# A change to a kernel

A Trainium2 kernel in raw Bass. Each change is traced through the code before it is run; then its result is given, and at the end why.

## The inputs

From the reference program:

~~~python
D_MODEL = 2048
BATCH = 1
SEQ = 256
DEPTH = 1
DEC_BATCH = 8
DEC_SEQ = 16
PAST_LEN = 128
CHUNK = 64
HEAD_DIM = 128
FOX_HEADS = 8
FOX_WIDTH = FOX_HEADS * HEAD_DIM
GDN_HEADS = 8
GDN_DK = 128
GDN_DV = 128
GDN_QK_WIDTH = GDN_HEADS * GDN_DK
GDN_V_WIDTH = GDN_HEADS * GDN_DV
GDN_CONV_CH = 2 * GDN_QK_WIDTH + GDN_V_WIDTH
CONV_W = 4
MIX_WIDTH = FOX_WIDTH + GDN_V_WIDTH
IN_SPLITS = (FOX_WIDTH, FOX_WIDTH, FOX_WIDTH, FOX_HEADS,
             GDN_QK_WIDTH, GDN_QK_WIDTH, GDN_V_WIDTH, GDN_HEADS, GDN_HEADS, GDN_V_WIDTH)
IN_COLS = sum(IN_SPLITS)
QBLK = 128
D_FF = ((8 * D_MODEL + 3 * 256 - 1) // (3 * 256)) * 256
DEEPNORM_ALPHA = (2 * DEPTH) ** 0.25
DEEPNORM_BETA = (8 * DEPTH) ** -0.25
FGATE_BIAS_MEAN = 2.0
DT_MIN = 0.001
DT_MAX = 0.1
LN_EPS = 1e-5
RMS_EPS = 1e-6
L2_EPS = 1e-6
kernel_name = 'hybrid_fox_gdn_streaming_encoder_step'
~~~

The reference program's inputs, by name, type and shape:

~~~text
x_prompt: float32 [1, 256, 2048]
x_sample: float32 [8, 16, 2048]
cache_fox_k: float32 [1, 8, 128, 8, 128]
cache_fox_v: float32 [1, 8, 128, 8, 128]
cache_fox_logf: float32 [1, 8, 128, 8]
state_gdn: float32 [1, 8, 8, 128, 128]
state_gdn_conv: float32 [1, 8, 3, 3072]
ln_in_g: float32 [2048]
ln_in_b: float32 [2048]
w_in: float32 [1, 2048, 7192]
fox_f_bias: float32 [1, 8]
fox_norm_w: float32 [1, 128]
gdn_conv_w: float32 [1, 4, 3072]
gdn_a_log: float32 [1, 8]
gdn_dt_bias: float32 [1, 8]
gdn_norm_w: float32 [1, 128]
w_out: float32 [1, 2048, 2048]
ln_mix_g: float32 [1, 2048]
ln_mix_b: float32 [1, 2048]
ffn_w_gate: float32 [1, 2048, 5632]
ffn_w_up: float32 [1, 2048, 5632]
ffn_w_down: float32 [1, 5632, 2048]
ln_ffn_g: float32 [1, 2048]
ln_ffn_b: float32 [1, 2048]
~~~

## The kernel

This version passes the check below. Parts that the changes do not touch are left out, as marked.

~~~python
from contextlib import ExitStack
import numpy as np
import concourse.bass as bass
from concourse import mybir
F32 = mybir.dt.float32
F32R = mybir.dt.float32r
I32 = mybir.dt.int32
ALU = mybir.AluOpType
ACT = mybir.ActivationFunctionType
AX = mybir.AxisListType.X
P = 128
D = 2048
TT = 3
TOK = TT * P
HEADS = 8
HD = 128
NB = 8
NQ = 16
# ... lines 19 to 27 left out
TAP = 4
# ... lines 29 to 72 left out
C_ID, C_ONE, C_LP, C_LS, C_UP, C_US = (P * n for n in range(6))
C_MP = 6 * P
C_MS = C_MP + 2 * P
C_LV = C_MS + 2 * P
# ... lines 77 to 93 stand in the diff
EARLY_TURN_AT = 8
OUT_STORE_AT = 26
GDN_KIND = (1, 0, 2)
LEVEL_AT = (0, 17, 20, 23, 27, 31, 34)
LEVELS_DONE = 37
# ... lines 99 to 125 left out
def encoder_layer(nc, x_prompt, x_sample, cache_k, cache_v, cache_logf, state_gdn, state_conv, ln_in_g, ln_in_b,
# ... lines 127 to 132 left out
    def sem(name):
        if name not in sems:
            sems[name] = top.enter_context(nc.semaphore(name))
        return sems[name]
# ... lines 137 to 142 left out
        return sem(next(name for name, steps in GATE_STEPS.items() if step in steps))
    def gate_count(step):
        return next(steps.index(step) + 1 for steps in GATE_STEPS.values() if step in steps)
    def pool_wait(pool, event, value):
        pool.wait_ge(event, value)
        pool.sem_inc(sem("pool_waited"), 1)
    def sb(ctx, name, shape, dt=F32):
        return ctx.enter_context(nc.sbuf_tensor(name, shape, dt))
    with top:
# ... lines 152 to 159 left out
        bank = [top.enter_context(nc.psum_tensor(f"bank{n}", [P, 512], F32)) for n in range(8)]
        ident, ones = cn[:, C_ID:C_ID + P], cn[:, C_ONE:C_ONE + P]
# ... lines 162 to 168 left out
        nwf = sb(top, "nwf", [P, 1])
# ... lines 170 to 172 left out
        def loads(sp, g, slot, parts, first=False):
# ... lines 174 to 199 left out
        def split_act(act, g0, n, i=0, per=0, width=CW):
# ... lines 201 to 204 left out
            nc.scalar.activation(w_hi[:, g % RING, 0:width], raw[:, g % RAW, 0:width], ACT.Copy).then_inc(sem("w_high"), 1)
        def split_dve(dve, g0, n, i=0, per=0, width=CW):
            g = g0 + n
            dve.wait_ge(sem("w_high"), g + per * i + 1)
            nc.vector.tensor_tensor(w_lo[:, g % RING, 0:width], raw[:, g % RAW, 0:width],
                                    w_hi[:, g % RING, 0:width], ALU.subtract).then_inc(sem("w_split"), 1)
        def keep_act(act, g, kept):
            act.wait_ge(sem(f"w_loaded{g % RAW}"), landed(g, 0, 0, 0))
            nc.scalar.activation(kept_hi[:, kept, :], raw[:, g % RAW, :], ACT.Copy).then_inc(sem("w_high"), 1)
# ... lines 214 to 258 left out
        def wait_acc(eng, name, block, t, g_end):
            if t < TT - 1:
                eng.wait_ge(sem(name + "_done"), (TT - 1) * block + t + 1)
            else:
                eng.wait_ge(sem("w_used"), g_end)
# ... lines 264 to 279 left out
        def link(dve, ins):
            chain[0] += 1
            ins.then_inc(sem("dve_chain"), 1)
# ... lines 283 to 327 left out
        def ln_val_act(act, norm, k, xt, gbc):
# ... lines 329 to 331 left out
            nc.scalar.activation(xt[:, k % 2, :], bank[6 + k % 2][:, 0:TOK], ACT.Identity,
                                 scale=gbc[:, 0, k:k + 1], bias=gbc[:, 1, k:k + 1]).then_inc(sem("n_val"), 1)
# ... lines 334 to 357 left out
        def early_val_act(act, t, xt, gbc):
            act.wait_ge(sem("n_ps"), KD + t + 1)
            for k in range(EARLY):
                nc.scalar.activation(xt[:, t, k * P:(k + 1) * P], EARLY_BANK[t][:, k * P:(k + 1) * P], ACT.Identity,
                                     scale=gbc[:, 0, k:k + 1], bias=gbc[:, 1, k:k + 1]).then_inc(sem("n_val"), 1)
# ... lines 363 to 370 left out
        def load_gb(eng, gb, g, b):
            eng.dma_start(gb[0], g.partition_broadcast(P)).then_inc(sem("gb_in"), 16)
            eng.dma_start(gb[1], b.partition_broadcast(P)).then_inc(sem("gb_in"), 16)
# ... lines 374 to 391 left out
        with mid:
            mixF_hi = sb(mid, "mixF_hi", [P, HEADS, TOK], F32R)
            mixF_lo = sb(mid, "mixF_lo", [P, HEADS, TOK], F32R)
            with ExitStack() as entry:
                gb0w = sb(entry, "gb0w", [P, 2, D])
            mixG_hi = sb(mid, "mixG_hi", [P, HEADS, TOK], F32R)
            mixG_lo = sb(mid, "mixG_lo", [P, HEADS, TOK], F32R)
# ... lines 399 to 413 left out
            nwg2 = sb(mid, "nwg2", [P, 1])
            gbuf = sb(mid, "gbuf", [P, TT, CW])
            with ExitStack() as ctx:
# ... lines 417 to 438 left out
                def start_pool(pool):
                    pool.dma_start(ident, const_in[:, C_ID:C_ID + P]).then_inc(sem("consts"), 16)
# ... lines 441 to 454 left out
                    pool.dma_start(nwf[:], fox_norm_w.rearrange("a p -> p a")).then_inc(sem("small"), 16)
# ... lines 456 to 503 left out
                def start_pe(pe):
                    def turns():
# ... lines 506 to 517 left out
                    nc.tensor.transpose(bank[5][:, 0:2 * KD], lnrows[:], ident[0:2 * KD, 0:2 * KD])\
                        .then_inc(sem("gb0_ps"), 1)
                    pe.wait_ge(sem("x_in2_0"), 16)
                    for _ in range(WARM_IN):
                        nc.tensor.matmul(bank[4][:, 0:P], ident, ident, start=True, stop=True)
                    ln_turn_pe(pe, 0, 0), ln_turn_pe(pe, 0, 1)
                    gemm(pe, G_FOX, NP_IN, aT_hi, aT_lo, 0, GATES, ACC, "acc", 0, first=True, between=Course(turns()),
                         ready=lambda n: pe.wait_ge(sem("n_low"), n + 1))
            b3, b4, b5, b6, b7 = bank[3:8]
# ... lines 527 to 532 stand in the diff
                return x.rearrange("p (a x) -> p a x", a=2)[:, :, 0:P].rearrange("p a (j x) -> p a j x", j=4)[:, :, :, 0:NQ]
            def of_parity(ps):
# ... lines 535 to 537 left out
            def per_token(x, h, n=TT):
                return x[:, 0:n, bass.ds(h, 1)].broadcast_to([P, n, HD])
            with ExitStack() as ctx:
# ... lines 541 to 543 left out
                qkT = work_a[:, NB * HD:NB * HD + 2 * TOK].rearrange("p (a c) -> p a c", a=2)
# ... lines 545 to 549 left out
                sc = sb(ctx, "sc", [P, TT, 2 * P])
                nmax = sb(ctx, "nmax", [P, TT])
                den = sb(ctx, "den", [P, TT])
# ... lines 553 to 558 stand in the diff
                gbias = sb(ctx, "gbias", [P, 24])
                alog = sb(ctx, "alog", [P, HEADS])
# ... lines 561 to 574 left out
                def gates_pe(pe):
# ... lines 576 to 580 left out
                    def sums(col, pairs):
                        for j, (l, r) in enumerate(pairs):
                            ins = nc.tensor.matmul(sums_ps[:, col:col + r.free_size()], l, r,
# ... lines 584 to 596 left out
                def gates_act(act):
# ... lines 598 to 600 left out
                    nc.scalar.activation(mag[:], mag[:], ACT.Exp, scale=-1.0).then_inc(gate_event("emag"), 1)
                    act.wait_ge(gate_event("emag"), gate_count("emag"))
                    nc.scalar.activation(mag[:], mag[:], ACT.Ln, bias=1.0).then_inc(gate_event("lnmag"), 1)
                def beta_act(act):
                    nc.scalar.activation(beta[:], gate[:, :, 16:24], ACT.Tanh, scale=0.5).then_inc(gate_event("tanhb"), 1)
# ... lines 606 to 654 left out
                def fox_pe(pe, h, first=False):
                    later = FIRST_LATER if first else 0
                    def W(name):
                        pe.wait_ge(sem(name), h + 1)
# ... lines 659 to 673 left out
                    if first:
# ... lines 675 to 680 left out
                        nc.tensor.transpose(b5[0:ROWS, 0:P], neg[:], ident).then_inc(sem("f_neg_ps"), 1)
# ... lines 682 to 699 left out
                    nc.tensor.transpose(b7[:, 0:P], sc[:, 2, 0:P], ident).then_inc(sem("f_pT_ps1"), 1)
# ... lines 701 to 703 left out
                    nc.tensor.matmul(b5[:, 0:P], pT[:, 0, :], v[:, 0, :], start=True, stop=True)
                    nc.tensor.matmul(b5[:, P:2 * P], pT[:, 1, :], v[:, 0, :], start=True, stop=False)
                    nc.tensor.matmul(b5[:, P:2 * P], pT[:, 2, :], v[:, 1, :], start=False, stop=True)
                    nc.tensor.matmul(b5[:, 2 * P:3 * P], pT[:, 3, :], v[:, 2, :], start=True, stop=False)
                    W("f_pT1")
                    pe.wait_ge(sem("vc_in"), 16 * (h + 1))
                    for a, j, c in pairs():
# ... lines 711 to 723 stand in the diff
                        act.wait_ge(sem(name), h + 1)
                    if first:
# ... lines 726 to 729 left out
                    nc.scalar.activation(qT, b3[:, 0:TOK], ACT.Copy, scale=SCALE)
                    act.wait_ge(sem("zeros"), 1)
                    nc.scalar.activation(by_parity(qm[:]), of_parity(b3[:, 2 * P:TOK]), ACT.Copy, scale=SCALE)\
                        .then_inc(sem("f_qT"), 1)
                    if first:
                        yield 6
                        beta_act(act)
                        yield 9
                        decays_act(act)
# ... lines 739 to 744 stand in the diff
                        last = nc.scalar.activation(sc[:, t, 0:w], sc[:, t, 0:w], ACT.Exp, bias=nmax[:, t:t + 1],
                                                    accum_out=den[:, t:t + 1])
                    last.then_inc(sem("f_p"), 1)
# ... lines 748 to 754 stand in the diff
                def fox_dve(dve, h, first=False):
                    later = FIRST_LATER if first else 0
                    def W(name):
                        dve.wait_ge(sem(name), h + 1)
                    own = [0]
                    def after(ins):
                        own[0] += 1
                        ins.then_inc(sem("f_own"), 1)
                        dve.wait_ge(sem("f_own"), F_OWN * h + own[0])
# ... lines 764 to 775 left out
                    nc.vector.tensor_copy(kT, b4[:, 0:TOK]).then_inc(sem("f_kT"), 1)
# ... lines 777 to 782 left out
                    if first:
# ... lines 784 to 792 left out
                        last.then_inc(sem("f_neg"), 1)
                        yield 12
# ... lines 795 to 800 stand in the diff
                    nc.vector.tensor_tensor(fb[:, 1:5, :], key_rows, tiles(cn[:, C_MP:C_MP + 4 * P], 4),
                                            ALU.add).then_inc(sem("f_fb"), 1)
                    yield 10 + later
                    W("f_sp_ps"), W("f_fb")
                    nc.vector.scalar_tensor_tensor(
                        out=sc[:, 1, :], in0=b3[:, 0:2 * P], scalar=cfox[:, 1, bass.ds(h, 1)],
                        in1=fb[:, 1:3, :].rearrange("p a c -> p (a c)"), op0=ALU.add, op1=ALU.add)
                    nc.vector.scalar_tensor_tensor(
                        out=sc[:, 0, 0:P], in0=b3[:, 2 * P:3 * P], scalar=cfox[:, 0, bass.ds(h, 1)],
# ... lines 810 to 835 left out
                    after(last)
                    for t in range(TT):
                        last = nc.vector.scalar_tensor_tensor(
                            out=sc[:, t, 0:HD], in0=fo[:, t, :], scalar=1.0, in1=fo[:, t, :], op0=ALU.mult,
                            op1=ALU.mult, accum_out=fss[:, t:t + 1])
                    after(last)
                    after(nc.vector.tensor_scalar(fss[:], fss[:], 1.0 / HD, 1e-6, ALU.mult, ALU.add))
                    yield 32 + later
# ... lines 844 to 851 stand in the diff
                        in1=mixF_hi[:, bass.ds(h, 1), :], op0=ALU.mult, op1=ALU.subtract).then_inc(sem("f_mix"), 1)
                    assert own[0] == F_OWN
                def first_evac(act, t):
                    wait_acc(act, "acc", 0, t, G_FOX + NP_IN)
                    nc.scalar.activation(fbuf[:, t, :], bank[t][:, 0:3 * HD], ACT.Copy)
                    nc.scalar.activation(gate[:, t, :], bank[t][:, 3 * HD:GATES], ACT.Copy).then_inc(sem("acc_free"), 1)
                def fox_evac(act, h, t):
                    wait_acc(act, "acc", h, t, G_FOX + NP_IN * (h + 1))
                    nc.scalar.activation(fbuf[:, t, :], bank[t][:, 0:3 * HD], ACT.Copy)\
                        .then_inc(sem("acc_free"), 1)
                def gdn_evac(act, h, t):
                    wait_acc(act, "acc", HEADS + h, t, G_GDN + NP_IN * (h + 1))
                    nc.scalar.activation(gbuf[:, t, :], bank[t][:, :], ACT.Copy).then_inc(sem("acc_free"), 1)
# ... lines 865 to 874 stand in the diff
                def fox_pool(pool):
                    def load_cache(dst, src, h, name):
                        pool.dma_start(dst[:], src[0, :, :, bass.ds(h, 1), :].rearrange("b t o d -> t b (o d)"))\
                            .then_inc(sem(name), 16)
                    def load_keys(h):
                        for j in range(HD // SQUARE):
                            pool.dma_start(
                                kc[SQUARE * j:SQUARE * (j + 1), :, :].rearrange("p b (i q) -> p b i q", q=SQUARE),
                                cache_k[0, :, :, bass.ds(h, 1), SQUARE * j:SQUARE * (j + 1)]
                                .rearrange("b (i p) o q -> p b i (o q)", p=SQUARE)).then_inc(sem("kc_in"), 16)
# ... lines 885 to 948 left out
            with ExitStack() as ctx:
                early = sb(ctx, "early", [P, 3 * SEG * (NQ + 3)])
                ext = early[:].rearrange("p (a s q) -> p a s q", a=3, s=SEG)
                A, B = (early[:, n * TOK:(n + 1) * TOK].rearrange("p (t c) -> p t c", t=TT) for n in range(2))
# ... lines 953 to 956 left out
                R, vn, nv = (work_a[:, (3 + n) * TOK:(4 + n) * TOK].rearrange("p (t c) -> p t c", t=TT)
# ... lines 958 to 961 left out
                go = dec
# ... lines 963 to 990 left out
                def tl(x, t, c=P):
                    return x[:, t * c:(t + 1) * c]
                def last_head(h):
                    return isinstance(h, int)
# ... lines 995 to 998 left out
                def turn_bank(h):
                    return b6 if last_head(h) else b3
                def gdn_pe(pe, h):
                    def W(name):
                        pe.wait_ge(sem(name), h + 1)
                    def L(name, n, per_head):
                        pe.wait_ge(sem(name), per_head * h + n)
                    yield 2
                    pe.wait_ge(sem("acc_free"), TT * (HEADS + h + 1))
                    for p, a in enumerate(GDN_KIND):
# ... lines 1009 to 1021 stand in the diff
                    for t in range(TT):
# ... lines 1023 to 1025 left out
                    L("g_cv", 2, 3)
                    for t in range(TT):
                        last = nc.tensor.transpose(tl(b5, t), tl(gqT, t), ident)
                    last.then_inc(sem("g_tok_ps"), 1)
                    for n in range(1, LEVELS):
# ... lines 1031 to 1042 left out
                        if 1 << n > SQUARE:
                            nc.tensor.transpose(tl(b5, 1), U[:, 0, :], ident).then_inc(sem("g_Ta_ps"), 1)
# ... lines 1045 to 1116 left out
                    nc.tensor.matmul(tl(b3, 1), qkdT[:, 1, :], vn[:, 1, :], start=True, stop=True)\
                        .then_inc(sem("g_o_ps"), 1)
                    nc.tensor.matmul(b4[:, 0:P], ke[:, 1, :], vn[:, 1, :], start=True, stop=True)\
                        .then_inc(sem("g_S2_ps"), 1)
                    if last_head(h):
                        W("g_S2_ps")
                    else:
# ... lines 1124 to 1134 stand in the diff
                    def L(name, n, per_head):
                        act.wait_ge(sem(name), per_head * h + n)
                    yield 2
                    for p, a in enumerate(GDN_KIND):
                        yield 2 + p
                        L("g_raw_ps", p + 1, 3)
                        nc.scalar.activation(ext[:, a, :, 3:], cvb[p][:, 0:TOK].rearrange("p (s q) -> p s q", q=NQ),
                                             ACT.Copy).then_inc(sem("g_ext"), 1)
                        nc.scalar.activation(cv[:, a, :], cvb[p][:, 0:TOK], ACT.Copy,
                                             scale=cw[:, bass.ds((TAP - 1) * 24 + a * 8 + h, 1)])\
# ... lines 1145 to 1162 left out
                    for t in range(TT):
                        last = nc.scalar.activation(ke[:, t, :], tl(b6, t), ACT.Copy, scale=eR[:, t, bass.ds(h, 1)])
                    last.then_inc(sem("g_ke"), 1)
                    for t in range(TT):
                        last = nc.scalar.activation(decT[:, t, :], tl(grow, t), ACT.Relu, bias=Gc[:, t, bass.ds(h, 1)])
                    last.then_inc(sem("g_fall"), 1)
# ... lines 1169 to 1174 stand in the diff
                    tanh(2)
                    yield LEVEL_AT[5]
                    L("g_tok_ps", 3, 3), L("g_nrs", ROOT_STEPS, ROOT_STEPS)
                    for t in range(TT):
                        last = nc.scalar.activation(nv[:, t, :], tl(b3, t), ACT.Copy, scale=nrs[:, t:t + 1])
# ... lines 1180 to 1182 left out
                    nc.scalar.activation(T[:, 0, :], tl(b5, 1), ACT.Copy).then_inc(sem("g_Ta"), 1)
                    W("g_Tb_ps")
                    nc.scalar.activation(T[:, 1, :], b7[:, 0:P], ACT.Copy).then_inc(sem("g_Tb"), 1)
                    def decays(streams):
                        for b in streams:
                            last = nc.scalar.activation(S[:, b, :], S[:, b, :], ACT.Copy,
                                                        scale=eL[:, 2 + b, bass.ds(h, 1)])
                        return last
                    yield LEVELS_DONE - 2
                    W("g_ks_ps")
                    decays(range(2))
                    nc.scalar.activation(zg[:], gbuf[:, :, 3 * HD:], ACT.Tanh, scale=0.5).then_inc(sem("g_thz"), 1)
                    yield LEVELS_DONE + 1
                    W("g_S1_ps")
                    nc.scalar.activation(S1[:], b4[:, 0:P], ACT.Copy).then_inc(sem("g_S1"), 1)
# ... lines 1198 to 1207 stand in the diff
                        dve.wait_ge(sem(name), h + 1)
                    def L(name, n, per_head):
                        dve.wait_ge(sem(name), per_head * h + n)
                    own = [0]
                    def after(ins):
                        own[0] += 1
                        ins.then_inc(sem("g_own"), 1)
                        L("g_own", own[0], G_OWN)
                    def col(x, t):
                        return x[:, t, bass.ds(h, 1)]
                    def conv(p, taps):
# ... lines 1219 to 1221 left out
                        for r in taps:
                            w = cw[:, bass.ds(r * 24 + a * 8 + h, 1)]
                            ins = V.scalar_tensor_tensor(out=out, in0=ext[:, a, :, r:r + NQ], scalar=w, in1=out,
                                                         op0=ALU.mult, op1=ALU.add)
                            if r < TAP - 2:
                                after(ins)
                            else:
                                ins.then_inc(sem("g_sum"), 1)
                    def silu(p):
                        a = GDN_KIND[p]
                        L("g_th", p + 1, 3)
                        V.scalar_tensor_tensor(out=cv[:, a, :], in0=cvb[p][:, 0:TOK], scalar=1.0, in1=cv[:, a, :],
                                               op0=ALU.add, op1=ALU.mult).then_inc(sem("g_cv"), 1)
                    yield 2
                    dve.wait_ge(sem("g_rows_in"), 16 * (h + 1))
                    for t in range(TT):
                        m = C_MP if t < 2 else C_MS
                        ins = V.scalar_tensor_tensor(out=dec[:, t, :], in0=tl(grow, t), scalar=col(Gc, t),
                                                     in1=cn[:, m + P:m + 2 * P], op0=ALU.add, op1=ALU.add)
                    ins.then_inc(sem("g_decin"), 1)
# ... lines 1242 to 1255 left out
                    for t in range(TT):
                        ins = V.scalar_tensor_tensor(out=A[:, t, :], in0=tl(b4, t), scalar=gkr[:, 0, t:t + 1],
                                                     in1=dec[:, t, :], op0=ALU.mult, op1=ALU.mult)
                    after(ins)
                    after(V.tensor_tensor(B, A, lv[0].unsqueeze(1).broadcast_to([P, TT, P]), ALU.mult))
                    V.tensor_tensor(T[:], ident.unsqueeze(1).broadcast_to([P, TT, P]), B, ALU.subtract)\
                        .then_inc(sem("g_T1"), 1)
                    W("g_T1")
                    V.transpose(U[:, 0, :], T[:, 0, :]).then_inc(sem("g_Ua"), 1)
# ... lines 1265 to 1270 stand in the diff
                        L("g_Zb_ps", n, LEVELS - 1)
                        V.tensor_tensor(Z[:, 1:m, :], tiles(b6[:, P:m * P], m - 1),
                                        lv[n].unsqueeze(1).broadcast_to([P, m - 1, P]), ALU.mult)\
# ... lines 1274 to 1277 left out
                        L("g_UZa_ps", n, LEVELS - 1), L("g_Ua", n, LEVELS)
                        V.tensor_tensor(U[:, 0, :], U[:, 0, :], tl(b5, 0), ALU.subtract).then_inc(sem("g_Ua"), 1)
# ... lines 1280 to 1282 left out
                        if 2 << n <= SQUARE:
                            m = n_tiles(n + 1)
                            L("g_Ua", n + 1, LEVELS)
                            V.transpose(T[:, 0, :], U[:, 0, :]).then_inc(sem("g_Ta"), 1)
                            L("g_Ub", n + 1, LEVELS)
                            V.transpose(T[:, 1:m, :], U[:, 1:m, :]).then_inc(sem("g_Tb"), 1)
# ... lines 1289 to 1294 left out
                        if n == 5:
                            W("g_qk_ps")
                            W("g_decTm")
                            V.tensor_tensor(qkdT[:], tiles(b4[:, P:4 * P]), decT[:], ALU.mult).then_inc(sem("g_qkdT"), 1)
# ... lines 1299 to 1305 left out
                            V.scalar_tensor_tensor(out=R[:, 2, :], in0=tl(b3, 1), scalar=gkp[:, 1:2],
                                                   in1=R[:, 2, :], op0=ALU.mult, op1=ALU.add).then_inc(sem("g_R2"), 1)
                            V.stream_shuffle(oq[:, 2, :], dec[:, 2, :], half_swap).then_inc(sem("g_oq2"), 1)
                    yield LEVELS_DONE
                    W("g_v2_ps")
                    V.tensor_copy(vn[:, 2, :], tl(b3, 0)).then_inc(sem("g_v2"), 1)
                    W("g_v0_ps")
                    V.tensor_copy(vn[:, 0, :], tl(b6, 0)).then_inc(sem("g_v0"), 1)
# ... lines 1314 to 1317 left out
                    V.tensor_scalar(oq[:, 1, :], b5[:, P:2 * P], col(eG, 1), None, ALU.mult).then_inc(sem("g_R1"), 1)
                    yield LEVELS_DONE + 4
                    W("g_v1_ps")
                    V.tensor_copy(vn[:, 1, :], tl(b6, 0)).then_inc(sem("g_v1"), 1)
# ... lines 1322 to 1333 left out
                    for t in range(TT):
                        ins = V.scalar_tensor_tensor(out=R[:, t, :], in0=go[:, t, :], scalar=1.0, in1=go[:, t, :],
                                                     op0=ALU.mult, op1=ALU.mult, accum_out=gss[:, t:t + 1])
                    after(ins)
                    after(V.scalar_tensor_tensor(out=gss[:], in0=gss[:], scalar=1.0 / HD, in1=floor[:], op0=ALU.mult,
                                                 op1=ALU.add))
                    rsqrt(grs[:], gss[:], pol[:], after)
                    L("g_zg", 2, 2)
# ... lines 1342 to 1348 stand in the diff
                        W("g_Ss_ps"), W("g_Sdec")
                    else:
                        W("g_Ss_ps"), W("g_Sdec")
                        prompt_state()
                    for j, (bk, c) in enumerate(stream_banks(h)):
# ... lines 1354 to 1364 stand in the diff
                def gdn_pool(pool, h):
                    G = nc.gpsimd
                    def W(name):
                        pool_wait(pool, sem(name), h + 1)
# ... lines 1369 to 1389 left out
                    pool_wait(pool, sem("g_cv"), 3 * h + 1)
# ... lines 1391 to 1394 left out
                    pool_wait(pool, sem("g_cv"), 3 * h + 2)
# ... lines 1396 to 1406 left out
                    def root(ins):
                        steps[0] += 1
                        ins.then_inc(sem("g_nrs"), 1)
                        pool_wait(pool, sem("g_nrs"), ROOT_STEPS * h + steps[0])
                    pool_wait(pool, sem("g_own"), G_OWN * h + G_NSS)
# ... lines 1412 to 1432 left out
                def load_state(eng, h):
                    eng.dma_start(S[:], state_gdn[0, :, bass.ds(h, 1)].rearrange("b o k v -> k b (o v)"))\
                        .then_inc(sem("g_S_in"), 16)
                def store_state(eng, h):
                    eng.wait_ge(sem("g_state"), h + 2)
                    eng.dma_start(o_sp[0, 0, bass.ds(h, 1)].rearrange("o k v -> (o k) v"), S1[:])\
                        .then_inc(sem("g_S_out"), 16)
# ... lines 1440 to 1450 stand in the diff
                    for n in range(RAW + A_DVE, NP_IN):
                        loads(sp, G_GDN + NP_IN + n, n % RAW, gdn_parts(1, n, n % RAW))
# ... lines 1453 to 1465 left out
                def gdn_stage_pool(pool):
# ... lines 1467 to 1469 left out
                    pool_wait(pool, sem("f_mix"), HEADS)
# ... lines 1471 to 1488 left out
                OUT_BANKS = (("acc", ACC, 2 * HEADS), ("accb", (b3, b4, b7), 0))
                def out_evac(dve, c, t):
                    name, banks, blk = OUT_BANKS[c % 2]
# ... lines 1492 to 1495 left out
                    xs = x_res[:, t, bass.ds(c * CW, CW)]
                    nc.vector.scalar_tensor_tensor(out=xs, in0=xs, scalar=ALPHA, in1=banks[t][:, :], op0=ALU.mult,
                                                   op1=ALU.add).then_inc(sem(name + "_free"), 1)
                def out_stats(dve, c, t):
                    name, banks, blk = OUT_BANKS[c % 2]
                    dve.wait_ge(sem(name + "_free"), TT * (blk + c // 2) + t + 1)
# ... lines 1502 to 1508 stand in the diff
                        nc.vector.tensor_scalar(eGm[:, a, :], eGs[:], parity[:, 1 - a:2 - a], None, ALU.mult)
# ... lines 1510 to 1527 left out
                def gdn_stage_pe(pe):
# ... lines 1529 to 1532 left out
                    def product(c, k, t):
                        n = OUT_AT[c, k]
                        g, kept = G_OUT + n, OUT_STREAM[n][2]
                        name, banks, blk = OUT_BANKS[c % 2]
                        hi, lo = (mixF_hi, mixF_lo) if k < HEADS else (mixG_hi, mixG_lo)
                        pe.wait_ge(sem("w_split"), g + 1)
                        if k == 0:
                            if c != 1:
                                pe.wait_ge(sem(name + "_free"), TT * (blk + c // 2 - 1) + t + 1)
                            elif t == 0:
                                pe.wait_ge(sem("g_own"), G_OWN * (HEADS - 1) + G_READ)
                            elif t == 1:
                                pe.wait_ge(sem("g_S1_new"), HEADS)
                            else:
                                pe.wait_ge(sem("g_state"), HEADS + 1)
                        if k >= HEADS:
                            pe.wait_ge(sem("g_mix"), k - HEADS + 2)
# ... lines 1550 to 1556 stand in the diff
                        elif t == TT - 1 and kept is None:
                            kept_next = n + 1 < NP_OUT and OUT_STREAM[n + 1][2] is not None
# ... lines 1559 to 1577 left out
        with ExitStack() as ctx:
# ... lines 1579 to 1703 left out
            def load_blocks(sp, i, m):
                sp.wait_ge(sem("h_stored"), 16 * (m + i) + 16)
                for r in range(4):
                    sp.dma_start(
                        hT_lo[SQUARE * r:SQUARE * (r + 1), bass.ds(4 * i, 4), :].bitcast(F32)
                        .rearrange("b k (a c) -> b k a c", c=SQUARE),
                        h_blocks.rearrange("(a b) (k r c) -> b k r a c", b=SQUARE, k=4, r=4)[:, :, r]).then_inc(sem("h_moved"), 16)
# ... lines 1711 to 1716 left out
            def moved_dve(dve, i, m):
                for t in range(TT):
                    yield MOVED_AT[t]
                    dve.wait_ge(sem("h_high"), TT * (m + i) + t + 1)
                    nc.vector.tensor_tensor(blocks_of(hT_lo, i, t), blocks_of(hT_lo, i, t).bitcast(F32),
                                            blocks_of(hT_hi, i, t), ALU.subtract).then_inc(sem("h_low"), 1)
# ... lines 1723 to 1730 left out
            def up_dve(dve, g0, j0, i):
# ... lines 1732 to 1747 left out
                dve.sem_inc(sem("acc2_free"), TT)
# ... lines 1749 to 1770 left out
            def dn1_product(pe, c, k, t):
# ... lines 1772 to 1774 left out
                name, banks, blk = down_banks(1, c)
# ... lines 1776 to 1790 left out
            def down_free(eng, half, c, t):
                name, _, blk = down_banks(half, c)
                eng.wait_ge(sem(name + "_free"), TT * (blk + (name == "acc2")) + t + 1)
            def down_evac(dve, half, c, t):
                name, banks, blk = down_banks(half, c)
# ... lines 1796 to 1859 left out
            def ffn_dve(dve):
                dve.sem_inc(sem("acc2_free"), TT)
# ... lines 1862 to 1891 left out
            def ffn_pe(pe):
# ... lines 1893 to 1904 left out
                for c in range(NCB):
                    name, banks, blk = down_banks(0, c)
# ... lines 1907 to 1919 left out
        with ExitStack() as ctx:
# ... lines 1921 to 1927 left out
            def centre(t, q):
                x, c = x_res[:, t, q * CW:(q + 1) * CW], slice(q * CW, (q + 1) * CW)
                nc.vector.scalar_tensor_tensor(out=x, in0=x, scalar=moments[:, t, 0:1], in1=gb_last[:, 0, c],
                                               op0=ALU.subtract, op1=ALU.mult).then_inc(sem("y_centred"), 1)
            def end_dve(dve):
                c = NCB - 1
                dve.wait_ge(sem("gb_in"), 64)
                for t in range(TT):
                    units = ((t, q) for q in range(QUARTERS))
                    def between_units(ins):
                        ins.then_inc(sem("dve_chain"), 1)
# ... lines 1939 to 2013 left out
~~~

## The check

Each version is built for the chip and then run in the instruction-level simulator with its race detector on. The run must end, and the outputs must be finite and agree with the reference within bounds. A version can fail by a data race, a semaphore race, a deadlock, NaN or inf, wrong values, a read of memory that it has not written, or a refusal by the build. The simulator fills memory that was never written with NaN and refuses most reads of bytes that still belong to an earlier tile.

## Change 1, to the kernel above

~~~diff
--- before.py
+++ after.py
@@ -77,17 +77,18 @@
 LEVELS = 7
 SQUARE = 32
 SAMPLE_LEVELS = 4
-F_OWN = 14
+F_OWN = 15
 ROWS = 2 * 3 * 8 + 8 * 8
 FIRST_LATER = 5
 FIRST_TURN_LATER = 2
 WARM_IN = 20
-G_OWN = 25
+G_OWN = 26
 G_READ = 15
 G_NSS = 5
 ROOT_STEPS = 12
 STORE_AT = 12
 MOVE_AT = (12, 15)
+TURN_STORE_AT, TURN_LOAD_AT, TURN_MIX_AT = 9, 11, 8
 MOVED_AT = (29, 35, 41)
 X_WHOLE_AT, X_WHOLE_STEP = 20, 6
 EARLY = 4
@@ -527,6 +528,18 @@
             def tiles(ap, n=TT):
                 return ap.rearrange("p (t c) -> p t c", t=n)
             rows = nc.dram_tensor("rows", (ROWS * P,), F32, kind="Internal").ap()
+            turns = nc.dram_tensor("turns", (TOK, HD), F32, kind="Internal").ap()
+            def turned_by_pe(h):
+                return isinstance(h, int) and h == HEADS - 1
+            def store_turned(sp, tile, ready, count):
+                sp.wait_ge(sem(ready), count)
+                sp.dma_start(turns.rearrange("(t p) f -> p t f", p=P), tile).then_inc(sem("o_stored"), 16)
+            def load_moved(sp, tile, h):
+                sp.wait_ge(sem("o_stored"), 16 * (h + 1))
+                for r in range(4):
+                    sp.dma_start(
+                        tile[SQUARE * r:SQUARE * (r + 1), :].rearrange("b (a c) -> b a c", c=SQUARE),
+                        turns.rearrange("(a b) (r c) -> b r a c", b=SQUARE, r=4)[:, r]).then_inc(sem("o_moved"), 16)
             def row_of(r, n=1):
                 return rows[bass.ds(r * P, n * P)]
             def by_parity(x):
@@ -553,6 +566,8 @@
                 rden = sb(ctx, "rden", [P, TT])
                 pT = sb(ctx, "pT", [P, 4, P])
                 fo = sb(ctx, "fo", [P, TT, HD])
+                fturn = sc[:].rearrange("p t c -> p (t c)")[:, 0:TOK]
+                fmoved = pT[:].rearrange("p t c -> p (t c)")[:, 0:TOK]
                 fss = sb(ctx, "fss", [P, TT])
                 frs = sb(ctx, "frs", [P, TT])
                 qT, kT = qkT[:, 0, :], qkT[:, 1, :]
@@ -711,13 +726,14 @@
                         last = nc.tensor.matmul(b5[c, 2 * P:3 * P], pm[:, a * P + 32 * j:a * P + 32 * j + 32],
                                                 vc[:, 2 * j + a, :], start=False, stop=(a == 1))
                     last.then_inc(sem("f_o_ps"), 1)
-                    yield 41 + min(later, FIRST_TURN_LATER)
-                    W("f_o")
-                    for t in range(TT):
-                        last = nc.tensor.transpose(b3[:, t * P:(t + 1) * P], fo[:, t, :], ident)
-                    last.then_inc(sem("f_oT_ps"), 1)
-                    yield 45 + later
-                    W("f_mix")
+                    if turned_by_pe(h):
+                        yield 41
+                        W("f_o")
+                        for t in range(TT):
+                            last = nc.tensor.transpose(b3[:, t * P:(t + 1) * P], fo[:, t, :], ident)
+                        last.then_inc(sem("f_oT_ps"), 1)
+                        yield 45
+                        W("f_mix")
                 def fox_act(act, h, first=False):
                     later = FIRST_LATER if first else 0
                     def W(name):
@@ -739,6 +755,11 @@
                         yield 13
                         act.wait_ge(sem("f_neg_ps"), 1)
                         nc.scalar.activation(negT[0:ROWS, :], b5[0:ROWS, 0:P], ACT.Copy).then_inc(sem("f_neg"), 1)
+                    else:
+                        yield TURN_MIX_AT
+                        act.wait_ge(sem("o_moved"), 64 * h)
+                        nc.scalar.activation(mixF_hi[:, bass.ds(h - 1, 1), :], fmoved.unsqueeze(1), ACT.Copy,
+                                             scale=nwf[:]).then_inc(sem("f_mix_hi"), 1)
                     yield 16 + later
                     W("f_max")
                     for t, w in ((0, P), (1, 2 * P), (2, 2 * P)):
@@ -748,7 +769,9 @@
                     yield 24 + later
                     W("f_pT_ps0")
                     nc.scalar.activation(pT[:, 0:4, :], tiles(b6[:, :], 4), ACT.Copy).then_inc(sem("f_pT0"), 1)
-                    yield 41 + min(later, FIRST_TURN_LATER)
+                    if not turned_by_pe(h):
+                        return
+                    yield 41
                     W("f_oT_ps")
                     nc.scalar.activation(mixF_hi[:, bass.ds(h, 1), :], b3[:, 0:TOK].unsqueeze(1), ACT.Copy, scale=nwf[:])\
                         .then_inc(sem("f_mix_hi"), 1)
@@ -795,6 +818,11 @@
                         W("f_row_ps")
                         key_rows = tiles(b7[:, :], 4)
                     else:
+                        dve.wait_ge(sem("f_mix_hi"), h)
+                        nc.vector.scalar_tensor_tensor(
+                            out=mixF_lo[:, bass.ds(h - 1, 1), :], in0=fmoved.unsqueeze(1), scalar=nwf[:],
+                            in1=mixF_hi[:, bass.ds(h - 1, 1), :], op0=ALU.mult, op1=ALU.subtract)\
+                            .then_inc(sem("f_mix"), 1)
                         dve.wait_ge(sem("f_rows_in"), 160 * h)
                         key_rows = frow
                     nc.vector.tensor_tensor(fb[:, 0, :], key_rows[:, 0, :], cn[:, C_MP + P:C_MP + 2 * P], ALU.add)
@@ -844,8 +872,15 @@
                     rsqrt(frs[:], fss[:], pol[:], after)
                     for t in range(TT):
                         last = nc.vector.tensor_scalar(fo[:, t, :], fo[:, t, :], frs[:, t:t + 1], None, ALU.mult)
+                    if not turned_by_pe(h):
+                        after(last)
+                        nc.vector.transpose(fturn, fo[:].rearrange("p t c -> p (t c)"))\
+                            .then_inc(sem("f_o"), 1)
+                        assert own[0] == F_OWN
+                        return
+                    own[0] += 1
                     last.then_inc(sem("f_o"), 1)
-                    yield 41 + min(later, FIRST_TURN_LATER)
+                    yield 41
                     W("f_mix_hi")
                     nc.vector.scalar_tensor_tensor(
                         out=mixF_lo[:, bass.ds(h, 1), :], in0=b3[:, 0:TOK].unsqueeze(1), scalar=nwf[:],
@@ -865,10 +900,21 @@
                 def fox_sp(sp):
                     for n in range(RAW + A_DVE, NP_IN):
                         loads(sp, NP_IN + n, n % RAW, fox_parts(1, n, n % RAW))
+                    def next_turn(n, h):
+                        if n == TURN_STORE_AT:
+                            store_turned(sp, fturn.rearrange("p (t c) -> p t c", t=TT), "f_o", h + 1)
+                        if n == TURN_LOAD_AT:
+                            if not isinstance(h, int):
+                                sp.wait_ge(sem("f_mix"), h)
+                            else:
+                                sp.wait_ge(sem("f_mix"), h)
+                            load_moved(sp, fmoved, h)
                     with sp.Fori(0, HEADS - 2) as i:
                         for n in range(NP_IN):
+                            next_turn(n, i)
                             loads(sp, 2 * NP_IN + n + NP_IN * i, n % RAW, fox_parts(i + 2, n, n % RAW))
                     for n in range(NP_IN):
+                        next_turn(n, HEADS - 2)
                         loads(sp, G_GDN + n, n % RAW, gdn_parts(0, n, n % RAW))
                     for n in range(RAW + A_DVE):
                         loads(sp, G_GDN + NP_IN + n, n % RAW, gdn_parts(1, n, n % RAW))
@@ -1009,13 +1055,11 @@
                         yield 2 + p
                         if p == 0:
                             W("g_state")
-                        if p == 2:
-                            W("g_mix")
                         for t in range(TT):
                             last = nc.tensor.transpose(tl(cvb[p], t), gbuf[:, t, a * HD:(a + 1) * HD], ident)
                         last.then_inc(sem("g_raw_ps"), 1)
                     yield 9
-                    L("g_cv", 1, 3), W("g_mix")
+                    L("g_cv", 1, 3)
                     for t in range(TT):
                         last = nc.tensor.transpose(tl(b6, t), tl(gkT, t), ident)
                     last.then_inc(sem("g_tok_ps"), 1)
@@ -1124,11 +1168,12 @@
                         W("g_vm")
                         streams(0), streams(1)
                     streams(2), streams(3).then_inc(sem("g_Ss_ps"), 1)
-                    yield LEVELS_DONE + 10
-                    W("g_o")
-                    for t in range(TT):
-                        last = nc.tensor.transpose(tl(turn_bank(h), t), go[:, t, :], ident)
-                    last.then_inc(sem("g_oT_ps"), 1)
+                    if last_head(h):
+                        yield LEVELS_DONE + 10
+                        W("g_o")
+                        for t in range(TT):
+                            last = nc.tensor.transpose(tl(turn_bank(h), t), go[:, t, :], ident)
+                        last.then_inc(sem("g_oT_ps"), 1)
                 def gdn_act(act, h):
                     def W(name):
                         act.wait_ge(sem(name), h + 1)
@@ -1169,6 +1214,10 @@
                     yield 12
                     W("g_fall")
                     nc.scalar.activation(decT[:], decT[:], ACT.Exp, scale=-1.0).then_inc(sem("g_decT"), 1)
+                    yield 14
+                    act.wait_ge(sem("o_moved"), 64 * (HEADS - 1 + h))
+                    nc.scalar.activation(mixG_hi[:, bass.ds(h, 1), :], vn.rearrange("p t c -> p (t c)").unsqueeze(1),
+                                         ACT.Copy, scale=nwg2[:]).then_inc(sem("g_mix_hi"), 1)
                     yield 16
                     squares(1, b5, qkdT)
                     yield LEVEL_AT[4]
@@ -1198,10 +1247,11 @@
                     decays(range(2, 5))
                     yield LEVELS_DONE + 4
                     decays(range(5, NB)).then_inc(sem("g_Sdec"), 1)
-                    yield 48
-                    W("g_oT_ps")
-                    nc.scalar.activation(mixG_hi[:, bass.ds(h, 1), :], turn_bank(h)[:, 0:TOK].unsqueeze(1), ACT.Copy,
-                                         scale=nwg2[:]).then_inc(sem("g_mix_hi"), 1)
+                    if last_head(h):
+                        yield 48
+                        W("g_oT_ps")
+                        nc.scalar.activation(mixG_hi[:, bass.ds((h + 1) % HEADS, 1), :], turn_bank(h)[:, 0:TOK].unsqueeze(1),
+                                             ACT.Copy, scale=nwg2[:]).then_inc(sem("g_mix_hi"), 1)
                 def gdn_dve(dve, h):
                     V = nc.vector
                     def W(name):
@@ -1265,6 +1315,12 @@
                     V.transpose(U[:, 1:3, :], T[:, 1:3, :]).then_inc(sem("g_Ub"), 1)
                     for n in range(1, LEVELS):
                         yield LEVEL_AT[n] - (SLOTS if n == 1 else 0)
+                        if n == 1:
+                            W("g_mix_hi")
+                            V.scalar_tensor_tensor(out=mixG_lo[:, bass.ds(h, 1), :],
+                                                   in0=vn.rearrange("p t c -> p (t c)").unsqueeze(1), scalar=nwg2[:],
+                                                   in1=mixG_hi[:, bass.ds(h, 1), :], op0=ALU.mult,
+                                                   op1=ALU.subtract).then_inc(sem("g_mix"), 1)
                         m = n_tiles(n)
                         L("g_Za_ps", n, LEVELS - 1)
                         V.tensor_tensor(Z[:, 0, :], tl(b4, 0), lv[n], ALU.mult).then_inc(sem("g_Za"), 1)
@@ -1342,7 +1398,13 @@
                     for t in range(TT):
                         ins = V.scalar_tensor_tensor(out=go[:, t, :], in0=go[:, t, :], scalar=grs[:, t:t + 1],
                                                      in1=zg[:, t, :], op0=ALU.mult, op1=ALU.mult)
-                    ins.then_inc(sem("g_o"), 1)
+                    if last_head(h):
+                        own[0] += 1
+                        ins.then_inc(sem("g_o"), 1)
+                    else:
+                        after(ins)
+                        V.transpose(R.rearrange("p t c -> p (t c)"), go[:].rearrange("p t c -> p (t c)"))\
+                            .then_inc(sem("g_o"), 1)
                     yield LEVELS_DONE + 8
                     if last_head(h):
                         yield LEVELS_DONE + 11
@@ -1354,11 +1416,13 @@
                         part = S[:, 2 * j:2 * j + 2, :].rearrange("p w c -> p (w c)")
                         ins = V.tensor_tensor(part, part, bk[:, c:c + 2 * P], ALU.add)
                     ins.then_inc(sem("g_state"), 1)
-                    yield 48
-                    W("g_mix_hi")
-                    V.scalar_tensor_tensor(out=mixG_lo[:, bass.ds(h, 1), :], in0=turn_bank(h)[:, 0:TOK].unsqueeze(1),
-                                           scalar=nwg2[:], in1=mixG_hi[:, bass.ds(h, 1), :], op0=ALU.mult,
-                                           op1=ALU.subtract).then_inc(sem("g_mix"), 1)
+                    if last_head(h):
+                        yield 48
+                        dve.wait_ge(sem("g_mix_hi"), h + 2)
+                        V.scalar_tensor_tensor(out=mixG_lo[:, bass.ds((h + 1) % HEADS, 1), :],
+                                               in0=turn_bank(h)[:, 0:TOK].unsqueeze(1), scalar=nwg2[:],
+                                               in1=mixG_hi[:, bass.ds((h + 1) % HEADS, 1), :], op0=ALU.mult,
+                                               op1=ALU.subtract).then_inc(sem("g_mix"), 1)
                     assert own[0] == G_OWN
                 def load_decay_rows(pool, h):
                     pool.dma_start(grow[:], row_of(3 * h, 3).partition_broadcast(P)).then_inc(sem("g_rows_in"), 16)
@@ -1440,11 +1504,14 @@
                     eng.dma_start(o_ss[0, :, bass.ds(h, 1)].rearrange("b o k v -> k b (o v)"), S[:])\
                         .then_inc(sem("g_S_out"), 16)
                 def next_state(eng, n, h):
+                    if n == STORE_AT - 1:
+                        store_turned(eng, R, "g_o", h + 1)
                     if n == STORE_AT:
                         store_state(eng, h)
                     if n == STORE_AT + 2:
                         eng.wait_ge(sem("g_S_out"), 32 * (h + 1))
                         load_state(eng, h + 1)
+                        load_moved(eng, vn.rearrange("p t c -> p (t c)"), HEADS - 1 + h)
                 def gdn_sp(sp):
                     sp.wait_ge(sem("f_kcT1"), HEADS)
                     load_state(sp, 0)
@@ -1502,7 +1569,6 @@
                     return row_stats(t, c)
                 def gdn_stage_dve(dve):
                     dve.sem_inc(sem("g_state"), 1)
-                    dve.sem_inc(sem("g_mix"), 1)
                     dve.wait_ge(sem("f_o_ps"), HEADS)
                     link(dve, nc.vector.stream_shuffle(eGs[:], eG[:, 2, :], half_swap))
                     for a in range(2):
@@ -1550,7 +1616,8 @@
                         high, less = (w_hi[:, g % RING, :], w_lo[:, g % RING, :]) if kept is None else \
                             (kept_hi[:, OUT_KEPT_AT + kept, :], kept_lo[:, OUT_KEPT_AT + kept, :])
                         for j, (l, r) in enumerate(((hi, high), (hi, less), (lo, high))):
-                            last = nc.tensor.matmul(banks[t][:, :], l[:, k % HEADS, t * P:(t + 1) * P], r,
+                            last = nc.tensor.matmul(banks[t][:, :], l[:, k if k < HEADS else (k + 1) % HEADS,
+                                                                      t * P:(t + 1) * P], r,
                                                     start=(k == 0 and j == 0), stop=(k == NP_IN - 1 and j == 2))
                         if k == NP_IN - 1 and (t < TT - 1 or c == NCB - 1):
                             last.then_inc(sem(name + "_done"), 1)
~~~

### Trace

1. Hunks in order.
- Constants: F_OWN 15, G_OWN 26, TURN_* slots.
- DRAM `turns` (384x128), `store_turned`, `load_moved`, semaphores o_stored and o_moved.
- `fturn` over sc, `fmoved` over pT.
- fox_pe: b3 turn only for head 7.
- fox_act, fox_dve: head h mixes head h-1 from `fmoved`. DVE transposes fo into sc.
- fox_sp: `next_turn` at n=9 and 11.
- gdn_pe: g_mix waits dropped, turn only for the last head.
- gdn_act, gdn_dve: mixG slot h gets vn. The last head also writes slot (h+1)%8.
- next_state: R stored, vn loaded.
- g_mix pre-increment dropped. product reads slot (k+1)%8 for k>=8.

2. Is the layout right? Vector transpose works in 32x32 blocks. With fo[32R+j, 128t+32q+i], `fturn` at [32R+i, 128t+32q+j] holds token 128t+32R+j, feature 32q+i. The store puts it at turns[128t+32R+i, 32q+j]. The load writes tile[32r+b, 32a+c] from turns[32a+b, 32r+c]; with a=4t+R, that is feature 32r+b, token 32a+c. So the tile is feature by token over 384 tokens, as the PE turn gave. Each SBUF destination starts at a partition in dim 0 with 32 rows, and later dims stay within the row.

3. Fox counts. SP runs i=0..5, then 6: seven stores (o_stored 112) and 28 loads (o_moved 448). Load h waits `16 * (h + 1)`, the full total. ACT in head h waits `64 * h`: head 1 needs 64, head 4 needs 256, head 7 needs 448. f_mix_hi then equals h, as DVE waits. Head 7 adds its own, reaching 8 = W. f_mix also ends at 8.

4. f_own: heads 0..6 signal the old 14 plus the one new `after`, 15. Head 7 bumps the Python count without an increment, but no later printed wait uses base F_OWN*8. G_OWN behaves alike: heads 0..6 signal 26, and `G_OWN * (HEADS - 1) + G_READ` still names read 15 of head 7.

5. Can `fmoved` be loaded while pT is in use? SP waited f_o h+1 at n=9; f_o follows f_o_ps, after PE's last pT read. The previous mix is covered by `sp.wait_ge(sem("f_mix"), h)`. ACT next writes pT after f_pT_ps0, which follows f_p and f_max; f_max is signalled on DVE after the mix instruction, and VectorE is strict FIFO. This order holds.

6. Can sc be overwritten while the store reads it? Head h+1 writes sc at `yield 10 + later`, after W("f_fb"), after the DVE mix, after f_mix_hi, after o_moved, which SP issued only after o_stored reached the full 16(h+1). `turns` itself is rewritten by store h+1 only after f_o h+2, later than that same chain.

7. PE no longer waits f_o or f_mix in heads 0..6. What did those guard? b5 is read by DVE into fo. In head h+1 the printed b5 products follow pT, hence f_p and f_max, hence later DVE work. Score products need f_kT, also a later DVE signal. b3 and b4 were read before f_p of the old head. Lines 659-673 and 682-699 are left out, so an early b5 write there cannot be ruled out on the page.

8. GDN counts. Head h loads wait 16*(8+h); stores made are 7+(h+1) = 8+h. ACT of head h waits 64*(7+h): head 0 needs 448, all fox; head 1 needs 512, seven fox plus one; head 7 needs 896. g_mix_hi is h+1 after the early mix and 9 after the last, which `h + 2` names. g_mix runs 1..9. product waits k-6: k=8 waits 2 and reads slot 1 (head 0's data, mixed in head 1), k=14 waits 8 and reads slot 7, k=15 waits 9 and reads slot 0 (head 7). Slot 0's first contents are overwritten before that read.

9. What does head 0 read from vn? vn is work_a columns 1536..1919. `qkT` covers 1024..1791, written by fox. Columns 1792..1919 need a fox writer, and lines 545-549 are left out. A clue: R, vn, nv end at column 2304, and 2304-1792 = 512 is exactly the four-tile width of `key_rows = frow`. That makes frow the likely tenant, filled by the row loads, but it is an inference. If nothing wrote them, head 0 would read memory that the kernel has not written. ACT's read follows g_fall and the DVE chain, so ordering against fox writes is fine.

10. vn reload in head h: SP first waits g_o h+1, then g_state h+2 through store_state, then g_S_out. g_state follows g_Ss_ps, the last PE product of the state, which PE issues after g_S2_ps and g_o_ps; matmuls complete in program order. So vn has no reader left. In head h+1, DVE writes vn from LEVELS_DONE on, after its own mix at slot 14. R: the store read ends before o_moved of head h+1, and the printed R writes come after DVE's g_mix_hi wait at slot 14; R's earlier writes are not printed.

11. Dropped g_mix waits in gdn_pe guarded the turn bank b3, which no dynamic head uses now. Before PE overwrites the conv banks it still has W("g_state") at p=0, signalled by DVE after all its earlier bank reads, and g_Sdec after ACT's. For head 7, b6 is turned at slot 47, after g_o.

12. Does SP block a cycle? Loads of block i+2 pass panel 10 before next_turn(11), while ACT sits at slot 8 of head i+1, in the same block at about panel 2 or 3 if slots are three per panel. This needs RAW + A_DVE of roughly 8; for GDN, n=14 against slot 14 needs about 9 or 10. Neither constant is printed. The start loop `range(RAW + A_DVE, NP_IN)` shows the sum is what runs ahead. TURN_MIX_AT=8 for n=11 and 14 for n=14 leave similar distance. SP's wait on g_o at n=11 comes before the g_state wait that already stood at n=12, so it is weaker. This stays open as the main deadlock risk.

13. Legality. Transposes are SBUF fp32 with 128x384 views. The mix uses `unsqueeze(1)` against [P,1,384], and nwf and nwg2 are [P,1] scalars. All operands start at partition 0. `turned_by_pe` needs head 7 as a static int, agreeing with SP's last store of head 6; the call is left out. Four loads share o_moved, but each wait asks for the full total and the next group starts only after the mix. `own[0] == F_OWN` holds on both branches.

14. Weighing: layout, counters, slot rotation and buffer reuse all close on printed lines. The riskiest new access is the load into vn, closed by `eng.wait_ge(sem("g_S_out"), 32 * (h + 1))` behind g_state. Left open are the run-ahead depth in step 12, head 0's read of columns 1792..1919, and the hidden b5 lines. The forecast is a pass, with deadlock as the next likeliest result.

Verdict before the run: it passes the check (chance of passing: 72 in 100).

### Result

The version deadlocked.

~~~text
DeadlockException: Deadlock detected!
simulate(): machine quiescent with 22 timeline(s) still parked — deadlock:
  core 0 I-2151: parked on SemWait { wait: SyncWait { sync_type: semaphore, id: 117, ant_name: Some("f_mix"), wait_mode: sem_ge_imm, wait_value: Some(8), wait_reg: None }, receive_overhead_ns: 8 }
  core 0 I-2959: parked on SemWait { wait: SyncWait { sync_type: semaphore, id: 185, ant_name: Some("f_oT_ps"), wait_mode: sem_ge_imm, wait_value: Some(8), wait_reg: None }, receive_overhead_ns: 8 }
  core 0 I-494: parked on SemWait { wait: SyncWait { sync_type: semaphore, id: 113, ant_name: Some("w_split"), wait_mode: sem_ge_imm, wait_value: Some(145), wait_reg: None }, receive_overhead_ns: 0 }
  core 0 I-5270: parked on SemWait { wait: SyncWait { sync_type: semaphore, id: 184, ant_name: Some("f_mix_hi"), wait_mode: sem_ge_imm, wait_value: Some(8), wait_reg: None }, receive_overhead_ns: 7 }
  core 0 I-8403: parked on SemWait { wait: SyncWait { sync_type: semaphore, id: 117, ant_name: Some("f_mix"), wait_mode: sem_ge_imm, wait_value: Some(8), wait_reg: None }, receive_overhead_ns: 29 }
[cut]
~~~

## Trying a fix

The printed part of the cut message has `f_oT_ps` parked at 8, the wait of `fox_act` in head 7: `W("f_oT_ps")` asks for `h + 1`. The change put the PE turn and its increment under `if turned_by_pe(h)`, so heads 0 to 6 add nothing and head 7 adds one: the count ends at 1. ACT never signals the eighth `f_mix_hi`, DVE stays on 8, and both `f_mix` waits for 8 follow. The `w_split` wait for 145 is likely starved behind them. `g_oT_ps` has the same slip under `if last_head(h)`: one increment against `W("g_oT_ps")`, again 8. Each ACT wait has to name the one turn made. Changing the two waits suffices; extra increments in turnless heads would signal no work.

~~~diff
--- before.py
+++ after.py
@@ -773,5 +773,5 @@
                         return
                     yield 41
-                    W("f_oT_ps")
+                    act.wait_ge(sem("f_oT_ps"), 1)
                     nc.scalar.activation(mixF_hi[:, bass.ds(h, 1), :], b3[:, 0:TOK].unsqueeze(1), ACT.Copy, scale=nwf[:])\
                         .then_inc(sem("f_mix_hi"), 1)
@@ -1250,5 +1250,5 @@
                     if last_head(h):
                         yield 48
-                        W("g_oT_ps")
+                        act.wait_ge(sem("g_oT_ps"), 1)
                         nc.scalar.activation(mixG_hi[:, bass.ds((h + 1) % HEADS, 1), :], turn_bank(h)[:, 0:TOK].unsqueeze(1),
                                              ACT.Copy, scale=nwg2[:]).then_inc(sem("g_mix_hi"), 1)
~~~

Each semaphore now receives one increment, on the last transpose of its only turn, and ACT waits for exactly that one. Head 7 can signal `f_mix_hi` and `f_mix` to 8, and the last GDN head can finish. No count or space changes elsewhere. The run had not reached the GDN heads, so the first read of `vn` and their part of the run-ahead of SP and of the dropped bank waits remain untested, but the printed lines support them. A pass is more likely than not. Chance of passing: 73 in 100.

The patched version failed with a data race.

~~~text
RaceCondition: Single-core race (core 0)
WRITE(dec) without proper synchronization with prior op READ(dec) which is DVE instruction #628, but this WRITE is only synchronized with DVE instructions through #627.
Prior Instruction I-5718 : DVE StreamTranspose wait:S[g_own]>=R[DVE_tmp_5715] out=[dt.float32@work_a_set+1152:[[2304, 128], [1, 384]]] in=[dt.float32@dec_set:[[384, 128], [1, 384]]]  update:S[g_o]++1
Current Instruction I-5296 : DVE TensorScalarPtr out=[dt.float32@dec_set:[[384, 128], [1, 128]]] in=[dt.float32@work_b_set+1536:[[2048, 128], [1, 128]], dt.float32@Gc_set:R[DVE_tmp_5299][[24, 128], [1, 1]], dt.float32@cn_set+896:[[2184, 128], [1, 128]]] op0=AluOpType.add reverse0=False op1=AluOpType.add reverse1=False apply_transpose=False is_tensor_scalar_addr=False is_scalar_tensor_tensor=True is_tensor_tensor_scan=False negate_second_output=False 
~~~

### A second try, on top of the first

The first deadlock is gone: the run now passes the fox heads and reaches a second fault that it hid. The prior instruction is the new `V.transpose` of `go` into `R`, which reads all 384 columns of `dec` (`go = dec`) and increments `g_o`. The current one is the `dec[:, t, :]` write that opens the next turn of `gdn_dve`. Before the change DVE ended a head on `W("g_mix_hi")`, behind ACT, PE's turn and `g_o`, so every reader of `go` had finished. That wait now stands only under `last_head(h)`; the next head first waits for `g_rows_in`, which does not cover the transpose, #628 against #627. Being on one engine does not show the transpose complete. The repair makes DVE wait for the previous head's `g_o`, count `h`, before it writes `dec`.

~~~diff
--- before.py
+++ after.py
@@ -1284,4 +1284,5 @@
                                                op0=ALU.add, op1=ALU.mult).then_inc(sem("g_cv"), 1)
                     yield 2
+                    dve.wait_ge(sem("g_o"), h)
                     dve.wait_ge(sem("g_rows_in"), 16 * (h + 1))
                     for t in range(TT):
~~~

Heads before `h` have issued exactly `h` increments of `g_o`, all earlier on DVE itself, so the wait is always met and closes the reported pair. Head 0 waits for 0. ACT and PE already reach the new head through `g_state`, and the fox transpose is covered by the `f_mix_hi` wait. The remaining risk is another access to `R` or `vn` in a left-out line, or a later fault not yet reached. A pass is more likely. Chance of passing: 72 in 100.

The patched version passed the check.

The passing run confirms the patched version as a whole; it was not run on a chip. The two ACT waits went in together, so neither is proven alone. The patch cures both faults: ACT waits for the one turn made, and DVE for the transpose that reads `go`. It gives up no part of the change, only issuing the next head's `dec` write before that transpose completes. The first try's reading of `w_split` guessed at left-out lines. Its sentence that the printed lines support the first read of `vn`, the run-ahead of SP and the dropped bank waits went too far: steps 7, 9 and 12 of the trace each left a point open on lines or constants that are not printed.

## Why change 1 failed

A wait for at least a count can pass only if that many increments are made. Before the change PE turned every head, so `h + 1` was the true count in each; the rule comes from the code's own arithmetic. A chip would hang too: the debugging page of the Trainium skill names unsatisfiable semaphore waits as a usual cause of hangs.

The second fault has another rule. A VectorE instruction that overwrites what an earlier one on the same engine reads needs a wait or an explicit drain that covers that read. The Bass code has to supply it, and the check's race detector holds it to that. Until the change, the wait at the end of every head gave this order as a side effect; the added transpose then made DVE itself the last reader of `go`.

The trace in hindsight. Step 3 failed. It closed head 7 with "Head 7 adds its own, reaching 8 = W", taking the eighth `f_mix_hi` for granted without counting the wait directly before it. Step 8 made the same omission for `g_oT_ps`: it counted `g_mix_hi` to 9 without the wait `W("g_oT_ps")`.

Step 4 recounted f_own and g_own, but the same recount was not made for the semaphores of the moved blocks. Step 12 placed the main deadlock risk in the loader's run-ahead; the passing run shows that it does not deadlock.

Step 10 followed the reuse of `vn` and `R`, the new transpose's output, but not of its input `go`, which is `dec`. Step 11 asked what PE's dropped waits guarded and did not ask it of DVE's wait at the end of a head. The printed diff shows that wait moved under `if last_head(h):`, and the write of `dec` opens the next head. Step 14's claim that "layout, counters, slot rotation and buffer reuse all close on printed lines" is therefore false for the counters and for buffer reuse.

To carry over. When a change puts a per-head increment or wait under a condition that holds for one head only, recount every wait on that semaphore, including waits hidden in a helper that adds `h + 1`, and ask which buffer reuse the removed wait protected, on its own engine too.
